# Two-layer transformer with attention, convolution, retention mixers, MLPs and expert routing

A Trainium2 kernel in Tile, and a series of changes to it. Each change is traced through the code, then its result is given.

The kernel runs two layers over 256 tokens held as two 128-row tiles, with weights streamed from HBM in `slab` pieces. Each slab and the activation that it multiplies are split into a high and a low F32R part, and `mm3` sums three products in PSUM. `add_norm` joins a mixer's or an MLP's output to the residual and normalises it with Square and Sqrt activations, while `ada` generators, advanced by `tick`, compute modulation vectors in the background. `staggered` traces the first half of each attention item a fixed lag ahead of its second half, so that softmax work overlaps the transposes and products of earlier items. Tile derives the waits from tile accesses, and pool depths such as four `acc`, four `wk` and four `pT` slots bound how much is live at once.

## The inputs

The reference program's inputs, by name, type and shape:

~~~text
x: float32 [1, 256, 1024]
c: float32 [1, 1024]
ctx: float32 [1, 256, 1024]
c_ctx: float32 [1024]
ada_w: float32 [2, 1024, 6144]
ada_b: float32 [2, 6144]
attn_w_in: float32 [1, 1024, 2304]
attn_w_out: float32 [1, 1024, 1024]
diff_lambda: float32 [1, 4, 64]
diff_subln_g: float32 [1, 128]
q_norm_g: float32 [1, 64]
k_norm_g: float32 [1, 64]
conv_w_in: float32 [1, 1024, 3072]
conv_w: float32 [1, 3, 1024]
conv_b: float32 [1, 1024]
conv_w_out: float32 [1, 1024, 1024]
mlp_w1: float32 [2, 1024, 4096]
mlp_w2: float32 [2, 4096, 1024]
ln_g: float32 [2, 2, 1024]
ln_b: float32 [2, 2, 1024]
mix_norm_g_2: float32 [1, 1024]
w_in_2: float32 [1, 1024, 6656]
ret_w_branch_2: float32 [1, 1024, 1024]
moba_q_gain_2: float32 [1, 64]
moba_k_gain_2: float32 [1, 64]
moba_w_branch_2: float32 [1, 512, 1024]
rel_bias_2: float32 [32, 8]
w_out_2: float32 [1, 1024, 1024]
ffn_norm_g_2: float32 [1, 1024]
peer_w_q_2: float32 [1, 1024, 2048]
peer_sub_keys_2: float32 [1, 8, 2, 128, 128]
peer_u_2: float32 [1, 16384, 1024]
peer_v_2: float32 [1, 16384, 1024]
~~~

## The kernel

This version passes the check below. Parts that the changes do not touch are left out, as marked.

~~~python
import math
from contextlib import ExitStack, contextmanager, nullcontext
import numpy as np
import concourse.bass as bass
import concourse.tile as tile
from concourse import mybir
F32 = mybir.dt.float32
F32R = mybir.dt.float32r
BF16 = mybir.dt.bfloat16
I32 = mybir.dt.int32
U32 = mybir.dt.uint32
AF = mybir.ActivationFunctionType
OP = mybir.AluOpType
AX = mybir.AxisListType
PSUM = bass.MemoryType.PSUM
DRAM = bass.MemoryType.DRAM
D = 1024
KD = 8
S = 256
NT = 2
HID = 4096
ALPHA = float(4 ** 0.25)
EPS = 1e-6
NEG = -1e30
GRID_W = 64
LAM_INIT = 0.8 - 0.6 * math.exp(0.0)
RECT = ((0, 1, 16), (1, 2, 8), (2, 4, 5), (4, 8, 3), (8, 16, 1))
NCAND = sum((b - a) * w for a, b, w in RECT)
TL = 384
CD = 512
VG = D - CD
RES = 2
ALAG = 2
AT = (2, 5, 8, 11, 12, 2, 17)
AHEAD = 5
LEAD = 14
SLACK = (2, 3)
NV = (2, 2)
FROM = 132
HOT, LAG = 8, 4
ROWS = 7
ORDERED = tuple(getattr(mybir.EngineType, e) for e in ("Activation", "DVE", "Pool"))
ENG0 = ("vs", "vs")
ENG1 = ("vs", "vv")
def shape_constants():
# ... lines 46 to 72 left out
    oh[:, dist < 0] = 0.0
    oh[32, dist < 0] = 1.0
    ident = np.eye(128, dtype=f)
    iota = np.broadcast_to(np.arange(128, dtype=f), (128, 128)).copy()
    sel = np.zeros((4, 32, 2), f)
    sel[:, 0, 0] = sel[:, 1, 1] = 1.0
    return {"k_sel": sel.reshape(128, 2), "k_tabs": np.ascontiguousarray(tabs.astype(f)), "k_dec": dec, "k_causal": causal, "k_oh": oh, "k_ident": ident,
            "k_iota": iota}
class Net:
    def __init__(self, tc, ins, out, dbg):
        self.tc, self.nc, self.i, self.out, self.dbg = tc, tc.nc, ins, out, dbg
        self.bg = []
        self.n, self.pace, self.credit = 0, 1.0, 0.0
        self.squared = self.rooted = None
        self.rows, self.mod, self.gate = {}, {}, {}
    def name(self, p):
        self.n += 1
        return f"{p}{self.n}"
    def dump(self, key, ap):
        if self.dbg and key in self.dbg:
            self.nc.sync.dma_start(self.dbg[key], ap)
    def tick(self):
        self.credit += self.pace
        while self.credit >= 1.0:
            self.credit -= 1.0
            if self.bg and next(self.bg[0], 0) is None:
                self.bg.pop(0)
    def finish(self, g):
        for _ in g:
            pass
        if g in self.bg:
            self.bg.remove(g)
    def mm3(self, ps, a, b, ak, bk, start, stop):
        nc = self.nc
        nc.tensor.matmul(ps, ak(a[0]), bk(b[0]), start=start, stop=False, skip_group_check=True)
        nc.tensor.matmul(ps, ak(a[0]), bk(b[1]), start=False, stop=False, skip_group_check=True)
        self.last = nc.tensor.matmul(ps, ak(a[1]), bk(b[0]), start=False, stop=stop, skip_group_check=True)
    def slab(self, src, k0, c0, w=512, pool=None, aside=False):
        nc = self.nc
        self.tick()
        raw = self.raw.tile([128, 2, 512], F32, name="raw")
        nc.sync.dma_start(raw[:, :, :w], src[k0 * 128:(k0 + 2) * 128, c0:c0 + w].rearrange("(k p) n -> p k n", p=128))
        pool = pool or self.wsp
        hi = pool.tile([128, 2, 512], F32R, name="whi")
        lo = pool.tile([128, 2, 512], F32R, name="wlo")
        after = self.squared if aside else self.rooted
        with self.tc.issue_after(after.ins) if after else nullcontext():
            nc.scalar.activation(hi[:, :, :w], raw[:, :, :w], AF.Copy)
        (nc.gpsimd if aside else nc.vector).tensor_tensor(lo[:, :, :w], raw[:, :, :w], hi[:, :, :w].bitcast(F32),
                                                          op=OP.subtract)
        return hi, lo
    def split(self, full, hi, lo):
        self.nc.scalar.activation(hi, full, AF.Copy)
        return self.nc.vector.tensor_tensor(lo, full, hi.bitcast(F32), op=OP.subtract)
    def acc(self):
        return self.ps.tile([128, 512], F32, name="acc", bufs=4)
    def wk(self):
        return self.ps.tile([128, 512], F32, name="wk", bufs=4)
    def rsqrt(self, x, n):
        nc = self.nc
        p = self.sm
        t = p.tile([128, 16], I32, name="rs_i")
        y = p.tile([128, 16], F32, name="rs_y", bufs=8)
        z = p.tile([128, 16], F32, name="rs_z")
# ... lines 137 to 143 left out
    def rsqrt_of_sum(self, ss):
        nc = self.nc
        v = self.sm.tile([128, 1], F32, name="rv_v")
        nc.vector.tensor_scalar(v, ss, 1.0 / D, EPS, op0=OP.mult, op1=OP.add)
        y = self.sm.tile([128, 1], F32, name="rv_y")
        z = self.sm.tile([128, 1], F32, name="rv_z")
        q = self.sm.tile([128, 1], F32, name="rv_q")
        self.root = nc.scalar.activation(q, ss, AF.Sqrt, bias=self.eps, scale=1.0 / D)
        nc.vector.reciprocal(y, q)
        nc.vector.tensor_tensor(z, y, y, op=OP.mult)
        nc.vector.scalar_tensor_tensor(z, z, -0.5, v, op0=OP.mult, op1=OP.mult)
        o = self.sm.tile([128, 1], F32, name="rv_o", bufs=6)
        nc.vector.scalar_tensor_tensor(o, z, 1.5, y, op0=OP.add, op1=OP.mult)
        return o
    def rms(self, src):
        nc = self.nc
        j = self.wd.tile([128, D], BF16, name="junk", bufs=1)
        ss = self.sm.tile([128, 1], F32, name="rms_s")
        nc.scalar.activation(j, src, AF.Square, accum_out=ss)
        return self.rsqrt_of_sum(ss)
    def transpose_in(self, src, t, hT, A=None, B=None, kd=KD):
        nc = self.nc
        sl = slice(t * 128, (t + 1) * 128)
        for g in range(kd // 4):
            ks = slice(g * 4, g * 4 + 4)
            pair = isinstance(hT, tuple)
            full = self.wd.tile([128, 4, 128], F32, name="full", bufs=3) if pair else hT[:, ks, sl]
# ... lines 171 to 191 left out
    def hT(self):
        return tuple(self.hp.tile([128, KD, S], F32R, name="hT", bufs=4) for _ in range(2))
    def x8(self, shape, dt=F32):
        return self.xp.tile(shape, dt, name="x8", bufs=3)
    def bcast(self, src, off, n=D, name="gb", pool=None, bufs=2):
        g = (pool or self.wd).tile([128, n], F32, name=name, bufs=bufs)
        self.nc.gpsimd.dma_start(g, bass.AP(tensor=src.tensor, offset=src.offset + off, ap=[[0, 128], [1, n]]))
        return g
    def lin_T(self, src, c0, n, acts, k=KD, skew=(), last=None, aside=()):
        for c in range(0, n, 512):
            w = min(512, n - c)
            slabs = {}
            for p0 in range(0, len(acts), 2):
                pair = acts[p0:p0 + 2]
                ps = [self.acc() for _ in pair]
                for k0 in range(0, k, 2):
                    if k0 not in slabs:
                        slabs[k0] = self.slab(src, k0, c0 + c, w, last if c + 512 >= n else None, c // 512 in aside)
                order = [(k0, x) for k0 in range(0, k, 2) for x in range(len(pair))]
                if c // 512 in skew:
                    order.sort(key=lambda o: o[1])
                for k0, x in order:
                    h, t = pair[x]
                    s = slice(t * 128, (t + 1) * 128)
                    for m in range(2):
                        kk = k0 + m
                        self.mm3(ps[x][:, :w], h, slabs[k0], lambda a: a[:, kk, s], lambda b: b[:, m, :w],
                                 kk == 0, kk == k - 1)
                    if k0 + 2 == k:
                        yield (h, t), c // 512, ps[x]
    def lin_F(self, hT, src, c0, first=False):
        if first:
            for (h, t), c, ps in self.lin_T(src, c0, 512, [(hT, 0), (hT, 1)], skew=(0,), aside=(0,)):
                o = self.wd.tile([128, 512], F32, name="mr", bufs=2)
# ... lines 226 to 242 left out
    def ada(self, l, g):
        nc = self.nc
        ps = self.wk()
        w = self.i["ada_w"][l]
        b = self.adp.tile([128, 512], F32, name="adab", bufs=1)
        ab = self.i["ada_b"]
        nc.gpsimd.memset(b, 0.0)
        for m in range(2):
            for j in range(4):
                nc.gpsimd.dma_start(b[32 * j + m:32 * j + m + 1, :],
                                    bass.AP(tensor=ab.tensor, offset=ab.offset + l * 6144 + g * 2048 + j * 512,
                                            ap=[[512, 1], [1, 512]]))
        raw = {}
        for n in range(2 * KD + 1):
            if n < 2 * KD:
                k, f = divmod(n, 2)
                raw[n] = self.adp.tile([128, 1024], F32, name="adaw", bufs=2)
                nc.sync.dma_start(raw[n], w[k * 128:(k + 1) * 128, g * 2048 + f * 1024:g * 2048 + f * 1024 + 1024])
            if n > 0:
                k, f = divmod(n - 1, 2)
                with self.tc.issue_after(self.last.ins):
                    for m in range(2):
                        j = 2 * f + m
                        nc.tensor.matmul(ps[32 * j:32 * j + 32, :], self.cT[:, k, :],
                                         raw[n - 1][:, m * 512:(m + 1) * 512], start=(k == 0), stop=(k == KD - 1),
                                         tile_position=(0, 32 * j), skip_group_check=True)
            if n < 2 * KD:
                yield 1
        rows = self.adp.tile([128, 512], F32, name="adar", bufs=2)
        nc.vector.tensor_tensor(rows, ps, b, op=OP.add)
        self.rows[l, g] = rows
        self.mod[l, g] = self.ada_fm(rows, f"m{l}{g}")
        if g:
            gt = self.dr.tile([D], F32, name=f"gate{l}{g}")
            for j in range(2):
                r = 32 * (j if g == 1 else 2 + j)
                nc.gpsimd.dma_start(gt[j * 512:(j + 1) * 512], rows[r:r + 1, :])
            self.gate[l, g] = gt
        yield None
    def ada_fm(self, rows, name):
        nc = self.nc
        p = self.wk()
        for c in range(4):
            nc.tensor.transpose(p[:, c * 128:(c + 1) * 128], rows[:, c * 128:(c + 1) * 128], self.ident)
        t = self.cp.tile([128, 2, 16], F32, name=name)
# ... lines 288 to 291 left out
    def add_norm(self, t, ps, gate):
        nc = self.nc
        r = self.wd.tile([128, D], F32, name="resid", bufs=RES)
        sm = self.sm.tile([128, 2], F32, name="ln_s")
        for c in range(2):
            s = slice(c * 512, (c + 1) * 512)
            nc.vector.tensor_tensor(r[:, s], ps[c], gate[:, s], op=OP.mult)
            nc.vector.scalar_tensor_tensor(r[:, s], self.X[:, t, s], ALPHA, r[:, s], op0=OP.mult, op1=OP.add,
                                           accum_out=sm[:, c:c + 1])
        nm = self.sm.tile([128, 1], F32, name="ln_m")
        nc.vector.scalar_tensor_tensor(nm, sm[:, 0:1], sm[:, 1:2], self.rD, op0=OP.add, op1=OP.mult)
        j = self.wd.tile([128, D], BF16, name="junk", bufs=1)
        ss = self.sm.tile([128, 1], F32, name="ln_q")
        sq = nc.scalar.activation(j, r, AF.Square, bias=nm, accum_out=ss)
        if t == 0:
            self.squared = sq
        rs = self.rsqrt_of_sum(ss)
        if t == 1:
            self.rooted = self.root
        nc.vector.tensor_scalar(r, r, nm, rs, op0=OP.add, op1=OP.mult)
        return r
    def affine_x(self, t, r, g, b):
        nc = self.nc
        nc.vector.tensor_tensor(self.X[:, t, :], r, g, op=OP.mult)
        nc.vector.tensor_tensor(self.X[:, t, :], self.X[:, t, :], b, op=OP.add)
    def affine_fm(self, gcol, bcol, sc, sh, name):
        nc = self.nc
        A = self.cp.tile([128, 8], F32, name=name + "A")
        B = self.cp.tile([128, 8], F32, name=name + "B")
        nc.vector.scalar_tensor_tensor(A, sc, 1.0, gcol, op0=OP.add, op1=OP.mult)
        nc.vector.scalar_tensor_tensor(B, sc, 1.0, bcol, op0=OP.add, op1=OP.mult)
        nc.vector.tensor_tensor(B, B, sh, op=OP.add)
        return A, B
    def mlp(self, l, hT, done, vectors):
        nc = self.nc
        w1, w2 = self.i["mlp_w1"][l], self.i["mlp_w2"][l]
        acc, hids = {}, {}
        def up(j):
            hid = self.x8([128, 2, 4, S], F32R)
            hids[j] = (hid[:, 0], hid[:, 1])
            for bs, ts, ps in self.lin_F(hT, w1, j * 512, first=(j == 0)):
                r = self.wd.tile([128, 512], F32, name="mr", bufs=2).rearrange("p (n t) -> p n t", n=ps.shape[1])
                nc.scalar.activation(r, ps, AF.Relu)
                nc.vector.tensor_tensor(r, r, r, op=OP.mult)
                self.split(r, hids[j][0][:, bs, ts], hids[j][1][:, bs, ts])
        def down(j, wx):
            if j == 0:
                acc.update({(c, t): self.acc() for t in range(NT) for c in range(2)})
            hid = hids.pop(j)
            slabs = {}
            if j < 7:
                order = [(k0, c, t) for k0 in (0, 2) for c in range(2) for t in range(NT)]
            else:
                order = [(k0, c, t) for t in range(NT) for c in range(2) for k0 in (0, 2)]
            for k0, c, t in order:
                if (k0, c) not in slabs:
                    slabs[k0, c] = self.slab(w2, j * 4 + k0, c * 512, pool=wx)
                s = slice(t * 128, (t + 1) * 128)
                for m in range(2):
                    kk = k0 + m
                    self.mm3(acc[c, t], hid, slabs[k0, c], lambda a: a[:, kk, s], lambda b: b[:, m, :],
                             j == 0 and kk == 0, j == 7 and kk == 3)
                if j == 7 and k0 == 2 and c == 1:
                    done(t, (acc[0, t], acc[1, t]))
        with self.tc.tile_pool(name=f"wx{l}", bufs=4, reuse_waits="tile") as wx:
            up(0)
            for j in range(8):
                if j < 7:
                    up(j + 1)
                if j == 1:
                    vectors()
                down(j, wx)
def staggered(n, first, second, lag):
    held = {}
    for k in range(n + lag):
        if k < n:
            held[k] = first(k)
        if k >= lag:
            second(k - lag, held.pop(k - lag))
def rope_apply(net, z, nh, cosT, sinT, dst, halfview, rstd=None):
    nc = net.nc
    n = nh * 64
    t1 = net.wa.tile([128, 512], F32, name="rp1", bufs=1)
    t2 = net.wa.tile([128, 512], F32, name="rp2", bufs=1)
# ... lines 376 to 394 left out
def head_rms(net, z, nh, scale=None):
    nc = net.nc
    n = nh * 64
    j = net.wa.tile([128, 512], F32, name="rp1", bufs=1)
    nc.scalar.activation(j[:, :n], z, AF.Square, scale=1.0 if scale is None else scale)
    ss = net.sm.tile([128, 8], F32, name="hss")
# ... lines 401 to 405 left out
    return r
def trans4(net, src, dst, n=4):
    nc = net.nc
    p = net.wk()
    for k in range(n):
        nc.tensor.transpose(p[:, k * 128:(k + 1) * 128], src[:, k * 128:(k + 1) * 128], net.ident)
    nc.scalar.activation(dst, p[:, :n * 128].rearrange("p (k t) -> p k t", k=n), AF.Copy)
def softmax_rows(net, sc, e):
    nc = net.nc
    m = net.sm.tile([128, 1], F32, name="smx")
    nc.vector.tensor_reduce(m, sc, axis=AX.X, op=OP.max, negate=True)
    ss = net.sm.tile([128, 1], F32, name="sms")
    net.exp = nc.scalar.activation(e, sc, AF.Exp, bias=m, accum_out=ss)
    r = net.sm.tile([128, 1], F32, name="smr")
    nc.vector.reciprocal(r, ss)
    return r
def start(net, hL, hC):
    nc, tc, i = net.nc, net.tc, net.i
    w = i["attn_w_in"][0]
    m00 = net.cp.tile([128, 2, KD, 2], F32, name="m00")
    acts = [(hC, 0), (hC, 1), (hL, 0), (hL, 1)]
    ps = [net.acc() for _ in acts]
    with tc.tile_pool(name="start", bufs=1, reuse_waits="tile") as st:
        bias = st.tile([128, 2, KD], F32, name="bias")
        nc.sync.dma_start(bias, i["k_b00"])
        sel = st.tile([128, 2], F32, name="sel")
        nc.sync.dma_start(sel, i["k_sel"])
        f = {m: net.x8([128, KD, S]) for m in (1, 0)}
        sl = {}
        def modulation(k):
            if k % 2 == 0 and k:
                sl[k] = sl[k + 1] = net.slab(w, k, 512)
            a = st.tile([128, KD, 2, 128], F32, name="a00", bufs=3)
            nc.sync.dma_start(a, i["k_a00"][k])
            if k % 2 == 0:
                for m, nm in ((1, "k_ctxT"), (0, "k_xT")):
                    nc.sync.dma_start(f[m][:, k:k + 2, :], i[nm][:, k:k + 2, :])
            if k == 0:
                sl[k] = sl[k + 1] = net.slab(w, k, 512)
            p = net.wk()
            for kk in range(KD):
                j = 32 * (kk % 4)
                nc.tensor.matmul(p[j:j + 32, 0:256], net.cT[:, kk, :], a[:, kk].rearrange("p s n -> p (s n)"),
                                 start=(kk < 4), stop=(kk >= 4), tile_position=(0, j), skip_group_check=True)
            r = st.tile([128, 2, 128], F32, name="r00", bufs=2)
            nc.scalar.activation(r.rearrange("p s n -> p (s n)"), p[:, 0:256], AF.Copy)
            p = net.wk()
            for s in range(2):
                nc.tensor.matmul(p[:, 2 * s:2 * s + 2], r[:, s, :], sel, start=True, stop=True)
            nc.vector.tensor_scalar(m00[:, 0, k, :], p[:, 0:2], bias[:, 0, k:k + 1], None, op0=OP.add)
            nc.vector.tensor_scalar(m00[:, 1, k, :], p[:, 2:4], bias[:, 1, k:k + 1], 1.0, op0=OP.add, op1=OP.add)
            for m, h in ((1, hC), (0, hL)):
                x = f[m][:, k, :]
                nc.vector.tensor_scalar(x, x, m00[:, 1, k, m:m + 1], m00[:, 0, k, m:m + 1], op0=OP.mult, op1=OP.add)
                net.first_done = net.split(x, h[0][:, k, :], h[1][:, k, :])
        def products(k, _):
            for j, (h, t) in enumerate(acts):
                s = slice(t * 128, (t + 1) * 128)
                net.mm3(ps[j], h, sl[k], lambda q: q[:, k, s], lambda b: b[:, k % 2, :], k == 0, k == KD - 1)
        staggered(KD, modulation, products, 1)
    return list(zip(acts, ps))
def first_attention(net, hL, hC, kps):
    nc, tc, i = net.nc, net.tc, net.i
    w = i["attn_w_in"][0]
    with tc.tile_pool(name="at", bufs=1, reuse_waits="tile") as ap:
        net.wa = ap
        qA = net.wd.tile([128, 4, S], F32, name="gb", bufs=2)
        kA = net.x8([128, 4, 512])
        qB = net.wd.tile([128, 4, S], F32, name="gb", bufs=2)
        kB = ap.tile([128, 2, 512], F32, name="kB")
        vA = net.x8([128, 4, 512])
        vB = ap.tile([128, 4, 128], F32, name="vB")
# ... lines 478 to 481 left out
        lv = ap.tile([128, 4, 64], F32, name="lv")
        nc.gpsimd.dma_start(lv, bass.AP(tensor=i["diff_lambda"].tensor, offset=i["diff_lambda"].offset,
                                        ap=[[0, 128], [64, 4], [1, 64]]))
        lj = ap.tile([128, 64], F32, name="lj")
        ls = ap.tile([128, 2], F32, name="ls")
# ... lines 487 to 491 left out
        nlam = ap.tile([128, 1], F32, name="nlam")
# ... lines 493 to 495 left out
        gt = ap.tile([128, NT, 6, 64], F32, name="gt")
# ... lines 497 to 507 left out
        def key_tile(h, t):
            return (2 if h is hL else 0) + t
        def qk_chunk(acts, dstq):
            for (h, t), ps in acts:
                o = net.wa.tile([128, 512], F32, name="qk_o", bufs=2)
# ... lines 513 to 522 left out
        def a_weights(t, only=None):
            s = slice(t * 128, (t + 1) * 128)
            ps = {}
            def scores(h):
                e = net.wd.tile([128, 2, 512], F32, name="resid", bufs=RES)
# ... lines 528 to 533 left out
                nr = net.sm.tile([128, 1], F32, name="nr")
# ... lines 535 to 538 left out
            def turn(h, e):
                net.tick()
                ps[h] = ap.tile([128, 4, 128], F32, name="pT", bufs=4)
                trans4(net, e[:, 0, :], ps[h])
# ... lines 543 to 546 left out
        def a_out(t, ps):
            s = slice(t * 128, (t + 1) * 128)
            o_ps = net.acc()
            for h in range(4):
                for kt in range(4):
                    nc.tensor.matmul(o_ps[:, h * 128:(h + 1) * 128], ps[h][:, kt, :],
                                     vA[:, kt, h * 128:(h + 1) * 128], start=(kt == 0), stop=(kt == 3))
            j = ap.tile([128, 512], F32, name="rp1", bufs=1)
            nc.scalar.activation(j, o_ps, AF.Square)
            ss = net.sm.tile([128, 8], F32, name="hss")
            nc.vector.tensor_reduce(ss[:, :4], j.rearrange("p (h d) -> p h d", h=4), axis=AX.X, op=OP.add)
            nc.vector.tensor_scalar(ss[:, :4], ss[:, :4], 1.0 / 128, EPS, op0=OP.mult, op1=OP.add)
            rs = net.rsqrt(ss[:, :4], 4)
            o = ap.tile([128, 512], F32, name="qk_o", bufs=2)
            ov = o.rearrange("p (h d) -> p h d", h=4)
            nc.vector.tensor_tensor(ov, o_ps.rearrange("p (h d) -> p h d", h=4),
                                    rs[:, :, None].to_broadcast([128, 4, 128]), op=OP.mult)
            nc.vector.tensor_tensor(ov, ov, gs[:, None, :].to_broadcast([128, 4, 128]), op=OP.mult)
            return o
        def a_turn_out(t, o):
            s = slice(t * 128, (t + 1) * 128)
            f = ap.tile([128, 4, 128], F32, name="pT", bufs=4)
            trans4(net, o, f)
            net.split(f, yT[0][:, 0:4, s], yT[1][:, 0:4, s])
        for (h, t), c, ps in net.lin_T(w, 2048, 256, ctx + lat):
            kt = key_tile(h, t)
            rs = head_rms(net, ps[:, 0:128], 2)
            o = net.wa.tile([128, 128], F32, name="bk_o", bufs=2)
# ... lines 575 to 582 left out
            od = net.wa.tile([128, 2, 2, 64], F32, name="bk_d", bufs=2)
# ... lines 584 to 586 left out
        for (h, t), c, ps in net.lin_T(w, 1536, 512, lat):
            rs = head_rms(net, ps, 8)
            o = net.wa.tile([128, 512], F32, name="qk_o", bufs=2)
            rope_apply(net, ps, 8, gt[:, t, 0, :], gt[:, t, 1, :], o, (2, 16), rs)
            trans4(net, o, qB[:, :, t * 128:(t + 1) * 128])
        p0 = a_weights(0)
        for (h, t), c, ps in net.lin_T(w, 1024, 512, ctx + lat):
            nc.scalar.activation(vA[:, key_tile(h, t), :], ps, AF.Copy)
        oa = {0: a_out(0, p0)}
        p1, a_scores, a_turn = a_weights(1, True)
        o_b, e_b = {}, {}
        def b_scores(n):
            t, h = divmod(n, 8)
            net.tick()
            r = slice(64 * (h % 2), 64 * (h % 2) + 64)
            if h % 2 == 0:
                e_b[0] = net.wd.tile([128, 2, 512], F32, name="resid", bufs=RES)
            e = e_b[0][:, h % 2, :]
            sc = net.wk()
            nc.tensor.matmul(sc, qB[r, h // 2, t * 128:(t + 1) * 128], kB[r, h // 4, :], start=True, stop=True)
            rr = softmax_rows(net, sc, e)
            nc.vector.tensor_scalar(e, e, rr, None, op0=OP.mult)
            return e
        def b_out(n, e):
            t, h = divmod(n, 8)
            r = slice(64 * (h % 2), 64 * (h % 2) + 64)
            if h == 0:
                o_b[t] = net.acc()
            pT = ap.tile([128, 4, 128], F32, name="pT", bufs=4)
            trans4(net, e, pT)
            for kt in range(4):
                nc.tensor.matmul(o_b[t][r, (h // 2) * 128:(h // 2 + 1) * 128],
                                 vB[:, kt, 64 * (h // 4):64 * (h // 4) + 64], pT[:, kt, :],
                                 start=(kt == 0), stop=(kt == 3), tile_position=(0, 64 * (h % 2)),
                                 skip_group_check=True)
            if h == 7:
                s = slice(t * 128, (t + 1) * 128)
                f = ap.tile([128, 4, 128], F32, name="pT", bufs=4)
                nc.vector.tensor_copy(f, o_b[t].rearrange("p (k t) -> p k t", k=4))
                net.split(f, yT[0][:, 4:8, s], yT[1][:, 4:8, s])
        def out1(n, e):
            oa[1] = a_out(1, p1)
        nothing = lambda *a: None
        both = [(b_scores, b_out, n) for n in range(16)]
        for n in range(4):
            both.insert(AT[n], (a_scores, a_turn, n))
        both.insert(AT[4], (nothing, out1, 0))
        for n in range(2):
            both.insert(AT[5 + n], (nothing, lambda n, e: a_turn_out(n, oa[n]), n))
        staggered(len(both), lambda k: both[k][0](both[k][2]), lambda k, e: both[k][1](both[k][2], e), ALAG)
    return yT
def conv_mix(net, hT, vec, yT):
    nc, tc, i = net.nc, net.tc, net.i
    w = i["conv_w_in"][0]
    cw = lambda tap, ch: vec[:, 64 + tap * 8 + ch:64 + tap * 8 + ch + 1]
    cb = lambda ch: vec[:, 88 + ch:88 + ch + 1]
    with tc.tile_pool(name="cv", bufs=1, reuse_waits="tile") as cp:
        for half in range(2):
            gc = cp.tile([128, 4, S], F32, name="gc", bufs=2)
            up = cp.tile([128, 4, S + 2], F32, name="up", bufs=2)
            y = cp.tile([128, 4, S], F32, name="cy", bufs=2)
            nc.vector.memset(up[:, :, 0:1], 0.0)
            nc.vector.memset(up[:, :, S + 1:S + 2], 0.0)
            for bs, ts, ps in net.lin_F(hT, w, 1024 + half * 512, first=(half == 0)):
                nc.scalar.activation(gc[:, bs, ts], ps, AF.Copy)
            for bs, ts, ps in net.lin_F(hT, w, 2048 + half * 512):
                nc.vector.tensor_tensor(up[:, bs, 1:S + 1], ps, gc[:, bs, :], op=OP.mult)
                for c in range(bs.start, bs.stop):
                    ch = half * 4 + c
                    nc.vector.tensor_scalar(y[:, c, :], up[:, c, 0:S], cw(0, ch), cb(ch), op0=OP.mult, op1=OP.add)
                    for tap in (1, 2):
                        nc.vector.scalar_tensor_tensor(y[:, c, :], up[:, c, tap:tap + S], cw(tap, ch), y[:, c, :],
                                                       op0=OP.mult, op1=OP.add)
            for bs, ts, ps in net.lin_F(hT, w, half * 512):
                nc.vector.tensor_tensor(y[:, bs, :], ps, y[:, bs, :], op=OP.mult)
                b = slice(half * 4 + bs.start, half * 4 + bs.stop)
                net.split(y[:, bs, :], yT[0][:, b, :], yT[1][:, b, :])
def second_mixer(net, hT, rs, done):
# ... lines 665 to 667 left out
    with tc.tile_pool(name="m2", bufs=1, reuse_waits="tile") as mp:
# ... lines 669 to 675 left out
        for a in range(2):
            for (h, t), c, ps in net.lin_T(w, 512 * a, 512, act, skew=(0,) if a == 0 else (), aside=(0,) if a == 0 else ()):
                o = mp.tile([128, 512], F32, name="qk_o", bufs=2)
                dr = net.sm.tile([128, 8], F32, name="dr")
# ... lines 680 to 685 left out
        def r_scores(h):
# ... lines 687 to 691 left out
            p = mp.tile([128, 3, 128], F32, name="rp", bufs=2)
# ... lines 693 to 696 left out
        def r_out(h, p):
# ... lines 698 to 707 left out
            for t in range(NT):
                mv = net.sm.tile([128, 4, 2], F32, name="gn_m")
                for k in range(4):
                    st = net.sm.tile([128, 6], F32, name="gn_s")
                    nc.vector.bn_stats(st, o_ps[t][:, k * 128:(k + 1) * 128])
                    nc.vector.bn_aggr(mv[:, k, :], st)
                ve = net.sm.tile([128, 4], F32, name="gn_v")
# ... lines 715 to 721 left out
        mqk = mp.tile([128, 2, 4, S], F32, name="mqk")
        mv_ = mp.tile([128, NT, 512], F32, name="mvv")
        for a, g in ((0, gq), (1, gk)):
            for (h, t), c, ps in net.lin_T(w, 3072 + 512 * a, 512, act):
                hr = head_rms(net, ps, 8, rs[:, t:t + 1])
                o = mp.tile([128, 512], F32, name="qk_o", bufs=2)
# ... lines 728 to 734 left out
        aT = net.hp.tile([128, 2, 4, S], F32R, name="hT", bufs=4)
        aT = (aT[:, 0], aT[:, 1])
        o_m, b_m = [net.acc() for _ in range(NT)], {}
        def m_scores(k):
# ... lines 739 to 741 left out
            if t == 0:
                b_m[0] = mp.tile([128, 256], F32, name="bias", bufs=3)
# ... lines 744 to 748 left out
            e = mp.tile([128, 256], F32, name="sme", bufs=4)[:, :n]
# ... lines 750 to 753 left out
        def m_out(k, e):
            h, t = divmod(k, NT)
            r = slice(64 * (h % 2), 64 * (h % 2) + 64)
            pT = mp.tile([128, 4, 128], F32, name="pT", bufs=2)
# ... lines 758 to 763 left out
        for t in range(NT):
            f = mp.tile([128, 4, 128], F32, name="pT", bufs=2)
# ... lines 766 to 768 left out
        for (h, t), c, ps in net.lin_T(w, 2048, 1024, act):
            s = slice(c * 512, (c + 1) * 512)
            g = mp.tile([128, 512], F32, name="qk_o", bufs=2)
            nc.scalar.activation(g, ps, AF.Silu, scale=rs[:, t:t + 1])
            nc.vector.tensor_tensor(ro[:, t, s], ro[:, t, s], g, op=OP.mult)
        m = [net.wd.tile([128, D], F32, name="gb", bufs=2) for _ in range(NT)]
        sg = [net.wd.tile([128, D], F32, name="resid", bufs=RES) for _ in range(NT)]
        for (h, t), c, ps in net.lin_T(w, 5632, 1024, act):
            nc.scalar.activation(sg[t][:, c * 512:(c + 1) * 512], ps, AF.Sigmoid,
                                 scale=rs[:, t:t + 1])
        for (h, t), c, ps in net.lin_T(i["moba_w_branch_2"][0], 0, 1024, [(aT, 0), (aT, 1)], k=4):
            s = slice(c * 512, (c + 1) * 512)
            nc.vector.tensor_tensor(m[t][:, s], ps, sg[t][:, s], op=OP.mult)
        sg = [net.wd.tile([128, D], F32, name="resid", bufs=RES) for _ in range(NT)]
        for (h, t), c, ps in net.lin_T(w, 4608, 1024, act):
            nc.scalar.activation(sg[t][:, c * 512:(c + 1) * 512], ps, AF.Sigmoid,
                                 scale=rs[:, t:t + 1])
        rT = net.hT()
        for t in range(NT):
            net.transpose_in(ro[:, t, :], t, rT)
        mT = net.hT()
        for (h, t), c, ps in net.lin_T(i["ret_w_branch_2"][0], 0, 1024, [(rT, 0), (rT, 1)], skew=(0, 1)):
            s = slice(c * 512, (c + 1) * 512)
            nc.vector.tensor_tensor(sg[t][:, s], ps, sg[t][:, s], op=OP.mult)
            nc.vector.tensor_tensor(m[t][:, s], m[t][:, s], sg[t][:, s], op=OP.add)
            if c == 1:
                net.transpose_in(m[t], t, mT)
# ... lines 796 to 800 left out
def peer_keys(net, hT, rs, dst, then):
    nc, tc, i = net.nc, net.tc, net.i
    w = i["peer_w_q_2"][0]
    with tc.tile_pool(name="pk", bufs=1, reuse_waits="tile") as kp:
        subT = kp.tile([128, 16, 128], F32, name="subT")
        nc.gpsimd.dma_start(subT, i["k_subT"])
        for c in range(4):
            qf = kp.tile([128, 4, S], F32, name="qf", bufs=2)
# ... lines 809 to 816 left out
            for k0 in range(0, KD, 2):
                if c in (1, 2):
                    sl.append(net.wsp.tile([128, 2, 512], F32R, name=("whi", "wlo")[c - 1]).bitcast(F32))
                else:
                    sl.append(net.raw.tile([128, 2, 512], F32, name="raw"))
                nc.sync.dma_start(sl[-1], w[k0 * 128:(k0 + 2) * 128, c * 512:(c + 1) * 512].rearrange(
                    "(k p) n -> p k n", p=128))
            if c == 0:
                for t in range(NT):
# ... lines 826 to 829 left out
                    o = net.wd.tile([128, 512], F32, name="mr", bufs=2)
# ... lines 831 to 845 left out
def top16(net, sp, src, n, name, v, f, scale):
    nc = net.nc
    ix = sp.tile([128, 16], U32, name=name + "i")
    s2 = sp.tile([128, 128], F32, name="ts", bufs=2)
# ... lines 850 to 858 left out
def in_order(tc):
# ... lines 860 to 863 left out
    for x in traced[n:]:
# ... lines 865 to 867 left out
        if e in last:
            tc.add_manual_dep(x, last[e].name, mybir.DependencyInfo(
                mybir.DependencyClass.NoSync, mybir.DependencyReason.DATA), reason="in order")
        last[e] = x
class Peer:
    def __init__(self, net, s, h2, pools):
# ... lines 874 to 876 left out
        self.e = [sp.tile([128, 128], I32, name=f"e{t}", bufs=1) for t in range(NT)]
        self.ef = [sp.tile([128, 128], F32, name=f"ef{t}", bufs=1) for t in range(NT)]
        self.w = [sp.tile([128, 128], F32, name=f"w{t}", bufs=1) for t in range(NT)]
        self.iota = sp.tile([128, 128], F32, name="iota", bufs=1)
# ... lines 881 to 886 left out
    def route(self, t, h):
# ... lines 888 to 890 left out
        one = sp.tile([128, 2, 16], F32, name="one")
        two = sp.tile([128, 2, 16], F32, name="two")
        both = sp.tile([128, 2, NCAND], F32, name="both")
# ... lines 894 to 905 left out
        if h % 2 == 0:
            self.v = sp.tile([128, 2, 16], F32, name="v")
        v2, v = self.v, self.v[:, h % 2, :]
        pos = sp.tile([128, 16], F32, name="pos")
        yield from top16(net, sp, cs, NCAND, "t3", v, pos, -128.0)
        ef = self.ef[t][:, o16]
        j = sp.tile([128, 16, NCAND], F32, name="ej", bufs=1)
# ... lines 913 to 919 left out
        if h % 2:
            nm = sp.tile([128, 2], F32, name="nm")
            nc.scalar.activation(nm, v2[:, :, 0], AF.Copy, scale=-1.0)
            g = sp.tile([128, 2, 16], F32, name="g")
            ss = sp.tile([128, 2], F32, name="gsum")
# ... lines 925 to 933 left out
    def row(self):
        self.turns += 1
        return self.rp.tile([128, D], F32, name=f"rows{self.turns % ROWS}")
    def gather(self, t, n):
        u = self.row()
        self.net.nc.gpsimd.indirect_dma_start(out=u, out_offset=None, in_=self.net.i["peer_u_2"][0],
                                              in_offset=bass.IndirectOffsetOnAxis(ap=self.e[t][:, n:n + 1], axis=0))
        return u
# ... lines 942 to 947 left out
    def use(self, t, w, v, vector=False):
        net = self.net
        nc = net.nc
        if vector:
            if self.sum[t] is None:
                self.sum[t] = self.dp.tile([128, VG], F32, name=f"sum{t}")
# ... lines 954 to 957 left out
        dg = self.dp.tile([128, 128], F32, name="diag", bufs=2)
# ... lines 959 to 968 left out
    def turn(self, t):
        net, sp = self.net, self.sp
        nc = net.nc
        i1 = self.dp.tile([128, 128], I32, name="diag", bufs=2)
        nc.vector.tensor_scalar(i1, self.e[t], 7, None, op0=OP.arith_shift_right)
        x = sp.tile([128, 2, 128], F32, name="i12", bufs=1)
# ... lines 975 to 979 left out
        self.col = sp.tile([128, 3, 128], F32, name="col", bufs=1)
        nc.vector.tensor_copy(self.col, p[:, :384].rearrange("p (k t) -> p k t", k=3))
        self.neg = sp.tile([128, 2, 128], F32, name="neg", bufs=1)
# ... lines 983 to 1025 left out
    def dense(self, p, v, t):
        for m in range(2):
            self.net.nc.tensor.matmul(self.acc[t][0][:, :CD], self.W[t][:, 2 * p + m, :], v[:, m, :],
                                      start=(p == 0 and m == 0), stop=(p == 63 and m == 1), skip_group_check=True)
    def run(self, W):
# ... lines 1031 to 1036 left out
        for n in range(-LEAD, N + 3):
# ... lines 1038 to 1044 left out
            if 0 <= n < N:
                t = n // 128
                k = n % 32
                if k == 0:
                    a[n // 32] = self.sp.tile([128, 32], F32, name="a")
# ... lines 1050 to 1125 left out
def build(tc, ins, out, dbg=None):
# ... lines 1127 to 1129 left out
    with ExitStack() as es:
        def pools(st, reuse="pool"):
            return lambda name, bufs=1, **k: st.enter_context(tc.tile_pool(name=name, bufs=bufs, reuse_waits=reuse, **k))
        P = pools(es)
# ... lines 1134 to 1138 left out
        net.ident = P("ident").tile([128, 128], F32, name="ident")
# ... lines 1140 to 1143 left out
        net.X = net.xp.tile([128, NT, D], F32, name="X")
        net.cT = cp.tile([128, KD, 32], F32, name="cT")
        craw = cp.tile([128, KD, 2], F32, name="craw")
        nc.sync.dma_start(craw, i["k_c"])
        nc.gpsimd.memset(net.cT, 0.0)
        warm = cp.tile([128, 1], F32, name="warm")
# ... lines 1150 to 1153 left out
        net.rD = cp.tile([128, 1], F32, name="rD")
        nc.vector.memset(net.rD, -1.0 / D)
        net.eps = cp.tile([128, 1], F32, name="eps")
        nc.vector.memset(net.eps, EPS)
        vec = cp.tile([128, 112], F32, name="vec")
# ... lines 1159 to 1162 left out
        with ExitStack() as e1:
# ... lines 1164 to 1166 left out
            net.adp = e3.enter_context(tc.tile_pool(name="adaw", bufs=1))
# ... lines 1168 to 1170 left out
            net.tabs = cp.tile([128, NT, 4, 64], F32, name="tabs")
            nc.gpsimd.dma_start(net.tabs, i["k_tabs"].rearrange("t p a d -> p t a d"))
            net.decay = cp.tile([128, NT, 2, 8], F32, name="decay")
            nc.gpsimd.dma_start(net.decay, i["k_dec"].rearrange("t p a h -> p t a h"))
            net.causal = cp.tile([128, 128], F32, name="causal")
            nc.gpsimd.dma_start(net.causal, i["k_causal"])
            nc.gpsimd.dma_start(vec, i["k_vec"])
            g01, g02 = net.ada(0, 1), net.ada(0, 2)
            net.bg = [g01, g02]
            yT = first_attention(net, hL, hC, kps)
            net.finish(g01)
            net.finish(g02)
            def after_norm(l, k, AB, then=None):
                box = {}
                def vectors():
                    with tc.issue_after(net.exp.ins):
                        nc.scalar.activation(warm, warm, AF.Sqrt)
                    box["gate"] = net.bcast(net.gate[l, k + 1], 0, name="gate", bufs=1)
                    box["g"] = net.bcast(i["ln_g"], (2 * l + k) * D)
                    box["b"] = net.bcast(i["ln_b"], (2 * l + k) * D)
                def done(t, ps):
                    if t == 0:
                        box["T"] = net.hT()
                    r = net.add_norm(t, ps, box["gate"])
                    box[t] = r
                    last = net.transpose_in(r, t, box["T"], *AB())
                    if t == 1:
                        with tc.issue_after(last.ins):
                            for tt in range(NT):
                                net.affine_x(tt, box[tt], box["g"], box["b"])
                                net.dump(f"x{2 * l + k + 1}_{tt}", net.X[:, tt, :])
                                if then:
                                    then(tt)
                return box, done, vectors
            def out_proj(src, yT, done, vectors, bufs):
                vectors()
                with tc.tile_pool(name="wo", bufs=bufs, reuse_waits="tile") as wo:
                    slabs = {}
                    for t in range(NT):
                        ps = [net.acc() for _ in range(2)]
                        for c in range(2):
                            for k0 in range(0, KD, 2):
                                if t == 0:
                                    slabs[c, k0] = net.slab(src, k0, c * 512, pool=wo if c else None)
                                for kk in (k0, k0 + 1):
                                    net.mm3(ps[c], yT, slabs[c, k0], lambda a: a[:, kk, t * 128:(t + 1) * 128],
                                            lambda b: b[:, kk - k0, :], kk == 0, kk == KD - 1)
                        done(t, ps)
            m01, m02 = net.mod[0, 1], net.mod[0, 2]
            A, B = net.affine_fm(gcol(0, 0), bcol(0, 0), m02[:, 0, 0:8], m01[:, 0, 8:16], "af0")
            box, done, vectors = after_norm(0, 0, lambda: (A, B))
            out_proj(i["attn_w_out"][0], yT, done, vectors, 4)
            g10, g11, g12 = (net.ada(1, g) for g in range(3))
            net.bg, net.pace = [g10, g11, g12], 0.62
            af1 = []
            def AB1():
                if not af1:
                    net.finish(g10)
                    m10 = net.mod[1, 0]
                    af1.append(net.affine_fm(gcol(0, 1), bcol(0, 1), m10[:, 0, 8:16], m10[:, 0, 0:8], "af1"))
                return af1[0]
            hT = box["T"]
            box, done, vectors = after_norm(0, 1, AB1)
            net.mlp(0, hT, done, vectors)
            net.scr = net.dr.tile([8, 128, TL], F32, name="scr")
            rb = net.wd.tile([33, 8], F32, name="rb", bufs=1)
            nc.vector.memset(rb, NEG)
            nc.gpsimd.dma_start(rb[0:32, :], i["rel_bias_2"])
            oh = net.wd.tile([128, 512], F32, name="mr", bufs=2)[:33, :TL]
            nc.gpsimd.dma_start(oh, i["k_oh"])
            p = net.wk()
            nc.tensor.matmul(p[0:8, :TL], rb, oh, start=True, stop=True)
            bt = net.wd.tile([128, 512], F32, name="mr", bufs=2)[:8, :TL]
            nc.scalar.activation(bt, p[0:8, :TL], AF.Copy)
            row = net.dr.tile([8, TL], F32, name="row")
            nc.gpsimd.dma_start(row, bt)
            nc.gpsimd.dma_start(net.scr, bass.AP(tensor=row.tensor, offset=row.offset,
                                                 ap=[[TL, 8], [0, 128], [1, TL]]))
            yT = net.hT()
            conv_mix(net, box["T"], vec, yT)
            net.finish(g11)
            net.finish(g12)
            m11, m12 = net.mod[1, 1], net.mod[1, 2]
            A, B = net.affine_fm(gcol(1, 0), bcol(1, 0), m12[:, 0, 0:8], m11[:, 0, 8:16], "af2")
            A1, B1 = A, B
            box, done, vectors = after_norm(1, 0, lambda: (A1, B1))
            out_proj(i["conv_w_out"][0], yT, done, vectors, 4)
            tail = {}
            rs = net.sm.tile([128, NT], F32, name="rs_in", bufs=1)
            def scale1(t):
                nc.vector.tensor_copy(rs[:, t:t + 1], net.rms(net.X[:, t, :]))
            A2 = cp.tile([128, 8], F32, name="af3A")
            B2 = cp.tile([128, 8], F32, name="af3B")
# ... lines 1264 to 1269 left out
            rs2 = net.sm.tile([128, NT], F32, name="rs_peer", bufs=1)
            def done2(t):
                net.dump(f"x5_{t}", net.X[:, t, :])
                if t == 0:
                    tail["T"] = net.hp.tile([128, KD, S], F32, name="hT", bufs=4)
# ... lines 1275 to 1288 left out
        with tc.tile_pool(name="work2", bufs=2, reuse_waits="tile") as net.wd:
# ... lines 1290 to 1292 left out
        W = [wp.tile([128, 128, 128], F32, name=f"W{t}") for t in range(NT)]
# ... lines 1294 to 1296 left out
_INS = ['x', 'ada_w', 'ada_b', 'attn_w_in', 'attn_w_out', 'diff_lambda', 'diff_subln_g', 'q_norm_g', 'k_norm_g',
# ... lines 1298 to 1315 left out
def kernel(**inputs):
# ... lines 1317 to 1320 left out
    for n, a in arrays(inputs).items():
        ins[f"in_{n}"] = a
        aps[n] = nc.dram_tensor(f"in_{n}", a.shape, mybir.dt.from_np(a.dtype), kind="ExternalInput").ap()
    out = nc.dram_tensor("out_0_dram", (1, S, D), F32, kind="ExternalOutput").ap()
# ... lines 1325 to 1329 left out
~~~

## The check

Each version is built for the chip and then run in the instruction-level simulator with its race detector on. The run must end, and the outputs must be finite and agree with the reference within bounds. A version can fail by a data race (a PSUM bank conflict among them), a semaphore race, a deadlock, NaN or inf, wrong values, a read of memory that it has not written, or a refusal by the build. The simulator fills memory that was never written with NaN and refuses most reads of bytes that still belong to an earlier tile. Tile gives a tile its slot at its first write; tiles of one tag take their slots in the order in which the code first writes them, while other ready work may be reordered; a deadlock over slots is found when the kernel is built.

## Change 1, to the kernel above

~~~diff
--- before.py
+++ after.py
@@ -1178,6 +1178,21 @@
             g01, g02 = net.ada(0, 1), net.ada(0, 2)
             net.bg = [g01, g02]
             yT = first_attention(net, hL, hC, kps)
+            net.scr = net.dr.tile([8, 128, TL], F32, name="scr")
+            with tc.tile_pool(name="rel", bufs=1, reuse_waits="tile") as rp:
+                rb = rp.tile([33, 8], F32, name="rb")
+                nc.vector.memset(rb, NEG)
+                nc.gpsimd.dma_start(rb[0:32, :], i["rel_bias_2"])
+                oh = rp.tile([33, TL], F32, name="oh")
+                nc.gpsimd.dma_start(oh, i["k_oh"])
+                p = net.wk()
+                nc.tensor.matmul(p[0:8, :TL], rb, oh, start=True, stop=True)
+                bt = rp.tile([8, TL], F32, name="bt")
+                nc.scalar.activation(bt, p[0:8, :TL], AF.Copy)
+                row = net.dr.tile([8, TL], F32, name="row")
+                nc.gpsimd.dma_start(row, bt)
+                nc.gpsimd.dma_start(net.scr, bass.AP(tensor=row.tensor, offset=row.offset,
+                                                     ap=[[TL, 8], [0, 128], [1, TL]]))
             net.finish(g01)
             net.finish(g02)
             def after_norm(l, k, AB, then=None):
~~~

The change builds the relative-bias table `net.scr` right after `first_attention`, in a new pool `rel`, and leaves the later build in place. Two things are to be checked: whether the `rel` tiles and their `wk` tile get room, and whether the second `scr` and `row` tiles of `net.dr` can follow the first and reach their readers fully written.

`first_attention` has returned, so its pool `at` is closed; its four `pT` slots alone covered 8,192 bytes per partition. `rel` needs 1,536 bytes each for `oh` and `bt` and 32 for `rb`. `tick` advances only `bg[0]`, so at most one of `g01` and `g02` has begun without ending. If one has, it holds one of four `wk` slots for its `ps`. The tile `p` needs one more; its matmul waits for the memset and load of `rb` and the load of `oh`, and the Copy into `bt` releases it. No `ada` instruction feeds this chain, so it gets its room and gives it back.

The first `row` is written from `bt` and read by one DMA, whose pattern `[[TL, 8], [0, 128], [1, TL]]` covers all 8 × 128 × 384 elements of `scr`. No printed line reads `net.scr` between the builds, so both first tiles end there, and their successors wait for nothing later. The second build fills its `scr` by the same pattern and rebinds `net.scr` before `conv_mix`; Tile holds later readers until that DMA completes.

Verdict: it passes the check.

Result: the version passed the check.

## Change 2, to the kernel above

~~~diff
--- before.py
+++ after.py
@@ -600,7 +600,7 @@
             net.tick()
             r = slice(64 * (h % 2), 64 * (h % 2) + 64)
             if h % 2 == 0:
-                e_b[0] = net.wd.tile([128, 2, 512], F32, name="resid", bufs=RES)
+                e_b[0] = net.wd.tile([128, 2, 512], F32, name="resid", bufs=2)
             e = e_b[0][:, h % 2, :]
             sc = net.wk()
             nc.tensor.matmul(sc, qB[r, h // 2, t * 128:(t + 1) * 128], kB[r, h // 4, :], start=True, stop=True)
@@ -624,16 +624,7 @@
                 f = ap.tile([128, 4, 128], F32, name="pT", bufs=4)
                 nc.vector.tensor_copy(f, o_b[t].rearrange("p (k t) -> p k t", k=4))
                 net.split(f, yT[0][:, 4:8, s], yT[1][:, 4:8, s])
-        def out1(n, e):
-            oa[1] = a_out(1, p1)
-        nothing = lambda *a: None
-        both = [(b_scores, b_out, n) for n in range(16)]
-        for n in range(4):
-            both.insert(AT[n], (a_scores, a_turn, n))
-        both.insert(AT[4], (nothing, out1, 0))
-        for n in range(2):
-            both.insert(AT[5 + n], (nothing, lambda n, e: a_turn_out(n, oa[n]), n))
-        staggered(len(both), lambda k: both[k][0](both[k][2]), lambda k, e: both[k][1](both[k][2], e), ALAG)
+        staggered(16, b_scores, b_out, 2)
     return yT
 def conv_mix(net, hT, vec, yT):
     nc, tc, i = net.nc, net.tc, net.i
~~~

The change reduces the last loop of `first_attention` to `b_scores` and `b_out`, dropping the calls of `a_scores`, `a_turn`, `out1` and `a_turn_out`, and writes one `resid` depth as 2. Two things are to be checked: whether two `resid` slots suffice for `b_scores` at a lag of two, and whether blocks 0:4 of `yT` are written for both token tiles before `out_proj` reads them.

`staggered(16, b_scores, b_out, 2)` traces `b_scores(k)` and then `b_out(k - 2)` at step k. One `resid` tile serves two heads: it is written at steps 2j and 2j + 1, and `b_out(2j + 1)` reads it last at step 2j + 3. The next but one is first written at step 2j + 4. Two slots suffice, and `RES` is 2 in any case.

The printed writer of blocks 0:4 is `net.split(f, yT[0][:, 0:4, s], yT[1][:, 0:4, s])` in `a_turn_out`, which was called only through the removed entries of `both`. `oa[0]` is still computed but never copied into `yT`; for the second tile `a_out` is not even called. `b_out` writes only blocks 4:8, at n = 7 and n = 15.

That write gives `yT` its slots. Tag `hT` has four, and `hL` and `hC`, two hi/lo pairs, came first, so blocks 0:4 lie on bytes of an earlier `hT` tile. The first `mm3` of `out_proj`, at `kk` = 0, reads `yT[0][:, 0, 0:128]`: bytes that still belong to that earlier tile. On a chip the stale input would enter the projection.

Verdict: it reads memory that it has not written, or goes out of bounds.

Result: the version read memory that it had not written, or went out of bounds.

~~~text
RuntimeError: Attempt to read data for sbuf tensor hT_659 (id: 99) accessed memory that's potentially conflicting with
  - hT_105 (line 193, 
~~~

## Change 3, on top of change 1

~~~diff
--- before.py
+++ after.py
@@ -1,5 +1,5 @@
 import math
-from contextlib import ExitStack, contextmanager, nullcontext
+from contextlib import ExitStack, contextmanager
 import numpy as np
 import concourse.bass as bass
 import concourse.tile as tile
@@ -31,7 +31,7 @@
 VG = D - CD
 RES = 2
 ALAG = 2
-AT = (2, 5, 8, 11, 12, 2, 17)
+AT = (2, 5, 8, 11, 13, 2, 19)
 AHEAD = 5
 LEAD = 14
 SLACK = (2, 3)
@@ -83,7 +83,6 @@
         self.tc, self.nc, self.i, self.out, self.dbg = tc, tc.nc, ins, out, dbg
         self.bg = []
         self.n, self.pace, self.credit = 0, 1.0, 0.0
-        self.squared = self.rooted = None
         self.rows, self.mod, self.gate = {}, {}, {}
     def name(self, p):
         self.n += 1
@@ -115,9 +114,7 @@
         pool = pool or self.wsp
         hi = pool.tile([128, 2, 512], F32R, name="whi")
         lo = pool.tile([128, 2, 512], F32R, name="wlo")
-        after = self.squared if aside else self.rooted
-        with self.tc.issue_after(after.ins) if after else nullcontext():
-            nc.scalar.activation(hi[:, :, :w], raw[:, :, :w], AF.Copy)
+        nc.scalar.activation(hi[:, :, :w], raw[:, :, :w], AF.Copy)
         (nc.gpsimd if aside else nc.vector).tensor_tensor(lo[:, :, :w], raw[:, :, :w], hi[:, :, :w].bitcast(F32),
                                                           op=OP.subtract)
         return hi, lo
@@ -148,7 +145,7 @@
         y = self.sm.tile([128, 1], F32, name="rv_y")
         z = self.sm.tile([128, 1], F32, name="rv_z")
         q = self.sm.tile([128, 1], F32, name="rv_q")
-        self.root = nc.scalar.activation(q, ss, AF.Sqrt, bias=self.eps, scale=1.0 / D)
+        nc.scalar.activation(q, ss, AF.Sqrt, bias=self.eps, scale=1.0 / D)
         nc.vector.reciprocal(y, q)
         nc.vector.tensor_tensor(z, y, y, op=OP.mult)
         nc.vector.scalar_tensor_tensor(z, z, -0.5, v, op0=OP.mult, op1=OP.mult)
@@ -302,12 +299,8 @@
         nc.vector.scalar_tensor_tensor(nm, sm[:, 0:1], sm[:, 1:2], self.rD, op0=OP.add, op1=OP.mult)
         j = self.wd.tile([128, D], BF16, name="junk", bufs=1)
         ss = self.sm.tile([128, 1], F32, name="ln_q")
-        sq = nc.scalar.activation(j, r, AF.Square, bias=nm, accum_out=ss)
-        if t == 0:
-            self.squared = sq
+        nc.scalar.activation(j, r, AF.Square, bias=nm, accum_out=ss)
         rs = self.rsqrt_of_sum(ss)
-        if t == 1:
-            self.rooted = self.root
         nc.vector.tensor_scalar(r, r, nm, rs, op0=OP.add, op1=OP.mult)
         return r
     def affine_x(self, t, r, g, b):
@@ -415,7 +408,7 @@
     m = net.sm.tile([128, 1], F32, name="smx")
     nc.vector.tensor_reduce(m, sc, axis=AX.X, op=OP.max, negate=True)
     ss = net.sm.tile([128, 1], F32, name="sms")
-    net.exp = nc.scalar.activation(e, sc, AF.Exp, bias=m, accum_out=ss)
+    nc.scalar.activation(e, sc, AF.Exp, bias=m, accum_out=ss)
     r = net.sm.tile([128, 1], F32, name="smr")
     nc.vector.reciprocal(r, ss)
     return r
@@ -433,14 +426,11 @@
         f = {m: net.x8([128, KD, S]) for m in (1, 0)}
         sl = {}
         def modulation(k):
-            if k % 2 == 0 and k:
-                sl[k] = sl[k + 1] = net.slab(w, k, 512)
             a = st.tile([128, KD, 2, 128], F32, name="a00", bufs=3)
             nc.sync.dma_start(a, i["k_a00"][k])
             if k % 2 == 0:
                 for m, nm in ((1, "k_ctxT"), (0, "k_xT")):
                     nc.sync.dma_start(f[m][:, k:k + 2, :], i[nm][:, k:k + 2, :])
-            if k == 0:
                 sl[k] = sl[k + 1] = net.slab(w, k, 512)
             p = net.wk()
             for kk in range(KD):
@@ -1198,8 +1188,6 @@
             def after_norm(l, k, AB, then=None):
                 box = {}
                 def vectors():
-                    with tc.issue_after(net.exp.ins):
-                        nc.scalar.activation(warm, warm, AF.Sqrt)
                     box["gate"] = net.bcast(net.gate[l, k + 1], 0, name="gate", bufs=1)
                     box["g"] = net.bcast(i["ln_g"], (2 * l + k) * D)
                     box["b"] = net.bcast(i["ln_b"], (2 * l + k) * D)
@@ -1218,19 +1206,13 @@
                                     then(tt)
                 return box, done, vectors
             def out_proj(src, yT, done, vectors, bufs):
+                got = {}
                 vectors()
                 with tc.tile_pool(name="wo", bufs=bufs, reuse_waits="tile") as wo:
-                    slabs = {}
-                    for t in range(NT):
-                        ps = [net.acc() for _ in range(2)]
-                        for c in range(2):
-                            for k0 in range(0, KD, 2):
-                                if t == 0:
-                                    slabs[c, k0] = net.slab(src, k0, c * 512, pool=wo if c else None)
-                                for kk in (k0, k0 + 1):
-                                    net.mm3(ps[c], yT, slabs[c, k0], lambda a: a[:, kk, t * 128:(t + 1) * 128],
-                                            lambda b: b[:, kk - k0, :], kk == 0, kk == KD - 1)
-                        done(t, ps)
+                    for (h, t), c, ps in net.lin_T(src, 0, 1024, [(yT, 0), (yT, 1)], skew=(0, 1), last=wo):
+                        got.setdefault(t, []).append(ps)
+                        if c == 1:
+                            done(t, got[t])
             m01, m02 = net.mod[0, 1], net.mod[0, 2]
             A, B = net.affine_fm(gcol(0, 0), bcol(0, 0), m02[:, 0, 0:8], m01[:, 0, 8:16], "af0")
             box, done, vectors = after_norm(0, 0, lambda: (A, B))
@@ -1247,20 +1229,6 @@
             hT = box["T"]
             box, done, vectors = after_norm(0, 1, AB1)
             net.mlp(0, hT, done, vectors)
-            net.scr = net.dr.tile([8, 128, TL], F32, name="scr")
-            rb = net.wd.tile([33, 8], F32, name="rb", bufs=1)
-            nc.vector.memset(rb, NEG)
-            nc.gpsimd.dma_start(rb[0:32, :], i["rel_bias_2"])
-            oh = net.wd.tile([128, 512], F32, name="mr", bufs=2)[:33, :TL]
-            nc.gpsimd.dma_start(oh, i["k_oh"])
-            p = net.wk()
-            nc.tensor.matmul(p[0:8, :TL], rb, oh, start=True, stop=True)
-            bt = net.wd.tile([128, 512], F32, name="mr", bufs=2)[:8, :TL]
-            nc.scalar.activation(bt, p[0:8, :TL], AF.Copy)
-            row = net.dr.tile([8, TL], F32, name="row")
-            nc.gpsimd.dma_start(row, bt)
-            nc.gpsimd.dma_start(net.scr, bass.AP(tensor=row.tensor, offset=row.offset,
-                                                 ap=[[TL, 8], [0, 128], [1, TL]]))
             yT = net.hT()
             conv_mix(net, box["T"], vec, yT)
             net.finish(g11)
~~~

The change alters two `AT` positions, drops the `issue_after` edges on `slab` and the warm Sqrt, moves a `slab` call, runs `out_proj` through `lin_T`, and removes the later `scr` build. Two things are to be checked: whether `pT` and `acc` tiles, first written in the new order, always find slots that earlier work can free, and whether `got` hands `done` both finished halves.

After the inserts at 2, 5, 8 and 11, index 12 of `both` holds item n = 8 of `b_out`. `both.insert(AT[4], ...)` at 13 puts `out1` behind it, and the insert at 2 shifts both by one. `staggered` runs the second halves in list order: `a_turn` for heads 0 to 3, with the fourth followed by `b_out(8)`, then `out1`.

Each `a_turn` fills one `pT` tile, `ps[h]`, which `a_out(1, p1)` in `out1` reads. After the fourth, all four `pT` slots are held. The `trans4` Copy of `b_out(8)` needs a fifth, so it waits for `a_out`'s matmuls, which write the `acc` tile `o_ps`. But n = 8 has h = 0, so `b_out(8)` also takes an `acc` tile, `o_b[1]`, first written by matmuls that read the fifth `pT`. Tag order puts that write before `o_ps`'s. So `pT` waits for `o_ps`, `o_ps` for `o_b[1]`, and `o_b[1]` for `pT`; a free `acc` slot does not break the circle.

`got` itself is sound: `lin_T` yields both tiles at c = 0, then at c = 1, in four `acc` slots. The circle lies ahead of it, in `first_attention`.

Verdict: it deadlocks.

Result: the version deadlocked.

~~~text
DeadlockException: Deadlock detected!
Tile raw_2279 (needed by I-2280, InstDMACopy from kernel.py::113) is waiting for a slot of tag 'raw' (without tag= or offset=, a tile's tag is its name) of pool 'raw' (bufs=4); all of that tag's slots are held by raw_2100, raw_2106, raw_2112, raw_2118.
Tile gb_2019 (needed by I-2020, InstDMACopy from kernel.py::195) is waiting for a slot of tag 'gb' (without tag= or offset=, a tile's tag is its name) of pool 'work' (bufs=2); all of that tag's slots are held by gb_2017, gb_455.
Tile adaw_2395 (needed by I-2396, InstDMACopy from kernel.py::257) is waiting for a slot of tag 'adaw' (without tag= or offset=, a tile's tag is its name) of pool 'adaw' (bufs=2); all of that tag's slots are held by adaw_2296, adaw_2310.
[cut]
~~~

## Change 4, on top of change 1

~~~diff
--- before.py
+++ after.py
@@ -83,7 +83,6 @@
         self.tc, self.nc, self.i, self.out, self.dbg = tc, tc.nc, ins, out, dbg
         self.bg = []
         self.n, self.pace, self.credit = 0, 1.0, 0.0
-        self.squared = self.rooted = None
         self.rows, self.mod, self.gate = {}, {}, {}
     def name(self, p):
         self.n += 1
@@ -115,8 +114,7 @@
         pool = pool or self.wsp
         hi = pool.tile([128, 2, 512], F32R, name="whi")
         lo = pool.tile([128, 2, 512], F32R, name="wlo")
-        after = self.squared if aside else self.rooted
-        with self.tc.issue_after(after.ins) if after else nullcontext():
+        with self.tc.issue_after(self.squared.ins) if aside else nullcontext():
             nc.scalar.activation(hi[:, :, :w], raw[:, :, :w], AF.Copy)
         (nc.gpsimd if aside else nc.vector).tensor_tensor(lo[:, :, :w], raw[:, :, :w], hi[:, :, :w].bitcast(F32),
                                                           op=OP.subtract)
@@ -148,7 +146,7 @@
         y = self.sm.tile([128, 1], F32, name="rv_y")
         z = self.sm.tile([128, 1], F32, name="rv_z")
         q = self.sm.tile([128, 1], F32, name="rv_q")
-        self.root = nc.scalar.activation(q, ss, AF.Sqrt, bias=self.eps, scale=1.0 / D)
+        nc.scalar.activation(q, ss, AF.Sqrt, bias=self.eps, scale=1.0 / D)
         nc.vector.reciprocal(y, q)
         nc.vector.tensor_tensor(z, y, y, op=OP.mult)
         nc.vector.scalar_tensor_tensor(z, z, -0.5, v, op0=OP.mult, op1=OP.mult)
@@ -306,8 +304,6 @@
         if t == 0:
             self.squared = sq
         rs = self.rsqrt_of_sum(ss)
-        if t == 1:
-            self.rooted = self.root
         nc.vector.tensor_scalar(r, r, nm, rs, op0=OP.add, op1=OP.mult)
         return r
     def affine_x(self, t, r, g, b):
@@ -415,7 +411,7 @@
     m = net.sm.tile([128, 1], F32, name="smx")
     nc.vector.tensor_reduce(m, sc, axis=AX.X, op=OP.max, negate=True)
     ss = net.sm.tile([128, 1], F32, name="sms")
-    net.exp = nc.scalar.activation(e, sc, AF.Exp, bias=m, accum_out=ss)
+    nc.scalar.activation(e, sc, AF.Exp, bias=m, accum_out=ss)
     r = net.sm.tile([128, 1], F32, name="smr")
     nc.vector.reciprocal(r, ss)
     return r
@@ -433,14 +429,11 @@
         f = {m: net.x8([128, KD, S]) for m in (1, 0)}
         sl = {}
         def modulation(k):
-            if k % 2 == 0 and k:
-                sl[k] = sl[k + 1] = net.slab(w, k, 512)
             a = st.tile([128, KD, 2, 128], F32, name="a00", bufs=3)
             nc.sync.dma_start(a, i["k_a00"][k])
             if k % 2 == 0:
                 for m, nm in ((1, "k_ctxT"), (0, "k_xT")):
                     nc.sync.dma_start(f[m][:, k:k + 2, :], i[nm][:, k:k + 2, :])
-            if k == 0:
                 sl[k] = sl[k + 1] = net.slab(w, k, 512)
             p = net.wk()
             for kk in range(KD):
@@ -1198,8 +1191,7 @@
             def after_norm(l, k, AB, then=None):
                 box = {}
                 def vectors():
-                    with tc.issue_after(net.exp.ins):
-                        nc.scalar.activation(warm, warm, AF.Sqrt)
+                    nc.scalar.activation(warm, warm, AF.Sqrt)
                     box["gate"] = net.bcast(net.gate[l, k + 1], 0, name="gate", bufs=1)
                     box["g"] = net.bcast(i["ln_g"], (2 * l + k) * D)
                     box["b"] = net.bcast(i["ln_b"], (2 * l + k) * D)
@@ -1218,19 +1210,13 @@
                                     then(tt)
                 return box, done, vectors
             def out_proj(src, yT, done, vectors, bufs):
+                got = {}
                 vectors()
                 with tc.tile_pool(name="wo", bufs=bufs, reuse_waits="tile") as wo:
-                    slabs = {}
-                    for t in range(NT):
-                        ps = [net.acc() for _ in range(2)]
-                        for c in range(2):
-                            for k0 in range(0, KD, 2):
-                                if t == 0:
-                                    slabs[c, k0] = net.slab(src, k0, c * 512, pool=wo if c else None)
-                                for kk in (k0, k0 + 1):
-                                    net.mm3(ps[c], yT, slabs[c, k0], lambda a: a[:, kk, t * 128:(t + 1) * 128],
-                                            lambda b: b[:, kk - k0, :], kk == 0, kk == KD - 1)
-                        done(t, ps)
+                    for (h, t), c, ps in net.lin_T(src, 0, 1024, [(yT, 0), (yT, 1)], skew=(0, 1), last=wo):
+                        got.setdefault(t, []).append(ps)
+                        if c == 1:
+                            done(t, got[t])
             m01, m02 = net.mod[0, 1], net.mod[0, 2]
             A, B = net.affine_fm(gcol(0, 0), bcol(0, 0), m02[:, 0, 0:8], m01[:, 0, 8:16], "af0")
             box, done, vectors = after_norm(0, 0, lambda: (A, B))
@@ -1247,20 +1233,6 @@
             hT = box["T"]
             box, done, vectors = after_norm(0, 1, AB1)
             net.mlp(0, hT, done, vectors)
-            net.scr = net.dr.tile([8, 128, TL], F32, name="scr")
-            rb = net.wd.tile([33, 8], F32, name="rb", bufs=1)
-            nc.vector.memset(rb, NEG)
-            nc.gpsimd.dma_start(rb[0:32, :], i["rel_bias_2"])
-            oh = net.wd.tile([128, 512], F32, name="mr", bufs=2)[:33, :TL]
-            nc.gpsimd.dma_start(oh, i["k_oh"])
-            p = net.wk()
-            nc.tensor.matmul(p[0:8, :TL], rb, oh, start=True, stop=True)
-            bt = net.wd.tile([128, 512], F32, name="mr", bufs=2)[:8, :TL]
-            nc.scalar.activation(bt, p[0:8, :TL], AF.Copy)
-            row = net.dr.tile([8, TL], F32, name="row")
-            nc.gpsimd.dma_start(row, bt)
-            nc.gpsimd.dma_start(net.scr, bass.AP(tensor=row.tensor, offset=row.offset,
-                                                 ap=[[TL, 8], [0, 128], [1, TL]]))
             yT = net.hT()
             conv_mix(net, box["T"], vec, yT)
             net.finish(g11)
~~~

The change keeps `slab`'s ordering edge only for `aside` slabs, drops the `net.exp` edge, moves a `slab` call in `modulation`, runs `out_proj` through `lin_T`, and removes the later `scr` build. Two things are to be checked: whether `self.squared` is set before the first `aside` slab is traced, and whether `out_proj` has slots for its slabs and four `acc` tiles until `done` reads them.

The expression `self.tc.issue_after(self.squared.ins) if aside else nullcontext()` looks at `self.squared` only for an `aside` slab. Printed calls pass `aside` in `lin_F` with `first` and in `second_mixer`. The earliest is `up(0)` of `net.mlp(0, hT, done, vectors)`, and its `hT` is `box["T"]` from the attention's `out_proj`, whose `done(0)` ran `add_norm` with `self.squared = sq`. The attribute exists by then. A slab without `aside` loses its edge; a Copy of it whose slots only products after a norm release is not ready before that norm.

In `out_proj`, `lin_T` draws four slabs from `wsp` at c = 0 and four from `wo`, depth 4, at c = 1. The version it starts from keeps four `wsp` slabs live from t = 0 to t = 1, so `wsp` holds four. Each chunk takes two `acc` tiles, four in all, the depth of the tag; those of `first_attention` are released by its own reads of them. `got[t]` has two halves when `done` runs at c = 1.

In `modulation` the slabs keep their order 0, 2, 4, 6, each traced before its `products`. The `scr` built after `first_attention` remains and is fully written by its broadcast DMA, so the removed build leaves no gap.

Verdict: it passes the check.

Result: the version passed the check.

## Change 5, on top of change 4

~~~diff
--- before.py
+++ after.py
@@ -1,5 +1,5 @@
 import math
-from contextlib import ExitStack, contextmanager, nullcontext
+from contextlib import ExitStack, contextmanager
 import numpy as np
 import concourse.bass as bass
 import concourse.tile as tile
@@ -114,8 +114,7 @@
         pool = pool or self.wsp
         hi = pool.tile([128, 2, 512], F32R, name="whi")
         lo = pool.tile([128, 2, 512], F32R, name="wlo")
-        with self.tc.issue_after(self.squared.ins) if aside else nullcontext():
-            nc.scalar.activation(hi[:, :, :w], raw[:, :, :w], AF.Copy)
+        nc.scalar.activation(hi[:, :, :w], raw[:, :, :w], AF.Copy)
         (nc.gpsimd if aside else nc.vector).tensor_tensor(lo[:, :, :w], raw[:, :, :w], hi[:, :, :w].bitcast(F32),
                                                           op=OP.subtract)
         return hi, lo
@@ -300,9 +299,7 @@
         nc.vector.scalar_tensor_tensor(nm, sm[:, 0:1], sm[:, 1:2], self.rD, op0=OP.add, op1=OP.mult)
         j = self.wd.tile([128, D], BF16, name="junk", bufs=1)
         ss = self.sm.tile([128, 1], F32, name="ln_q")
-        sq = nc.scalar.activation(j, r, AF.Square, bias=nm, accum_out=ss)
-        if t == 0:
-            self.squared = sq
+        nc.scalar.activation(j, r, AF.Square, bias=nm, accum_out=ss)
         rs = self.rsqrt_of_sum(ss)
         nc.vector.tensor_scalar(r, r, nm, rs, op0=OP.add, op1=OP.mult)
         return r
@@ -1191,7 +1188,6 @@
             def after_norm(l, k, AB, then=None):
                 box = {}
                 def vectors():
-                    nc.scalar.activation(warm, warm, AF.Sqrt)
                     box["gate"] = net.bcast(net.gate[l, k + 1], 0, name="gate", bufs=1)
                     box["g"] = net.bcast(i["ln_g"], (2 * l + k) * D)
                     box["b"] = net.bcast(i["ln_b"], (2 * l + k) * D)
~~~

The change removes the `issue_after` edge from `aside` slabs, the recording of `self.squared`, and the warm Sqrt activation in `vectors`. Two things are to be checked: whether the `whi` Copy of an `aside` slab, now free to precede `add_norm`'s Square, waits on nothing that depends on that Square, and whether no remaining code needs `self.squared`, `nullcontext` or the rewritten `warm`.

An `aside` slab's Copy reads `raw` and writes `whi` from `wsp`, so it waits for its load and for slots of those tags. Ahead of `mlp(0, ...)`, the last `wsp` slabs are the four of c = 0 in `out_proj`; those of c = 1 come from `wo`. The c = 0 products release them, reading only `yT` and slabs. A `raw` slot is released by an earlier slab's subtract. Ahead of `conv_mix`, the slabs outside `wx` belong to `up`, whose products all feed `down` before its last `done`. None of these needs the Square, so a Copy in front of it on the Scalar engine still finishes.

`slab` held the printed read of `self.squared` and the printed use of `nullcontext`; both go with the recording and the import. The removed Sqrt rewrote `warm` in place, and no printed instruction reads the value. `rsqrt_of_sum` still issues its own Sqrt. The Trainium skill's page "ScalarE: Activation LUTs" states that a compiler pass puts a table load before every activation that needs one, so correctness never rested on the warming.

Verdict: it passes the check.

Result: the version passed the check.
